# A change to a kernel

A Trainium2 kernel in raw Bass for eight cores. Each change is traced through the code before it is run; then its result is given, and at the end why.

## The inputs

From the reference program:

~~~python
D_MODEL = 1024
BATCH = 2
SEQ = 8192
DEPTH = 4
N_A = DEPTH // 2
N_B = DEPTH - N_A
POOL_WINDOWS = (2, 4, 8, 16)
POOL_GROUPS = len(POOL_WINDOWS)
GC = D_MODEL // POOL_GROUPS
HEAD_DIM = 64
N_HEADS = D_MODEL // HEAD_DIM
N_KV = max(1, N_HEADS // 8)
GROUP = N_HEADS // N_KV
WINDOW = 128
BLK = WINDOW
D_FF = 2816
CONV_W = 3
EPS = 1e-5
kernel_name = "yoco_pool_swa_sink_convffn"
def setup_inputs(seed: int = 0) -> dict:
    key = jax.random.key(seed)
    ks = jax.random.split(key, 20)
    f32 = jnp.float32
    nrm = lambda k, shp, s: jax.random.normal(k, shp, f32) * s
    KVW = 2 * N_KV * HEAD_DIM
    QW = N_HEADS * HEAD_DIM
    return {
        "x": nrm(ks[0], (BATCH, SEQ, D_MODEL), 1.0),
        "norm1_g": 1.0 + nrm(ks[1], (DEPTH, D_MODEL), 0.02),
        "norm2_g": 1.0 + nrm(ks[2], (DEPTH, D_MODEL), 0.02),
        "pool_w": nrm(ks[3], (N_A, POOL_GROUPS, GC, GC), GC ** -0.5),
        "pool_scale": 1.0 + nrm(ks[4], (N_A, D_MODEL), 0.02),
        "kv_norm_g": 1.0 + nrm(ks[5], (D_MODEL,), 0.02),
        "w_kv": nrm(ks[6], (D_MODEL, KVW), D_MODEL ** -0.5),
        "b_kv": nrm(ks[7], (KVW,), 0.02),
        "w_q": nrm(ks[8], (N_B, D_MODEL, QW), D_MODEL ** -0.5),
        "b_q": nrm(ks[9], (N_B, QW), 0.02),
        "sinks": nrm(ks[10], (N_B, N_HEADS), 1.0),
        "w_o": nrm(ks[11], (N_B, QW, D_MODEL), QW ** -0.5),
        "b_o": nrm(ks[12], (N_B, D_MODEL), 0.02),
        "ffn_up": nrm(ks[13], (DEPTH, D_MODEL, 2 * D_FF), D_MODEL ** -0.5),
        "ffn_conv_w": nrm(ks[14], (DEPTH, CONV_W, 2 * D_FF), CONV_W ** -0.5),
        "ffn_conv_b": nrm(ks[15], (DEPTH, 2 * D_FF), 0.02),
        "ffn_down": nrm(ks[16], (DEPTH, D_FF, D_MODEL), D_FF ** -0.5),
        "final_g": 1.0 + nrm(ks[17], (D_MODEL,), 0.02),
    }
~~~

## The kernel

This version passes the check below. Parts that the changes do not touch are left out, as marked.

~~~python
import numpy as np
from contextlib import ExitStack
import concourse.bass as bass
import concourse.mybir as mybir
from concourse.bass_utils import run_bass_kernel_spmd
F32 = mybir.dt.float32
BF16 = mybir.dt.bfloat16
AF = mybir.ActivationFunctionType
ALU = mybir.AluOpType
NCORES = 8
D = 1024
NCH = 8
SEQ = 8192
TOWN = 2048
HX = 168
TT = TOWN + HX
DFF = 2816
NFC = 22
DEPTH = 4
N_A = 2
EPS = 1e-5
KOFF = 132
ALLC = list(range(NCH))
NSLOT = 4
SLOT = 2816
FFN_TILES = [
    [(-150, 584), (584, 1316), (1316, 2048)],
    [(-132, 584), (584, 1316), (1316, 2048)],
    [(-2, 684), (684, 1366), (1366, 2048)],
# ... lines 30 to 38 stand in the diff
    ms = o0 - 2 if m == 0 else o0
    mid = (ms - (16 if m == 0 and l < N_A else 0) + e) // 4 * 2
# ... lines 41 to 80 left out
    col = np.arange(128)[None, :]
# ... lines 82 to 94 left out
        t0 = (core % 4) * TOWN
# ... lines 96 to 114 left out
        masks = np.zeros((128, 5, 128), np.float32)
# ... lines 116 to 124 left out
TILES = [(l, m) for l in range(DEPTH) for m in range(3)]
NT = len(TILES)
# ... lines 127 to 130 left out
        self.pre = pre
        self.f0 = f0
        self.rel = rel
# ... lines 134 to 139 left out
    def next(self, fills=1):
        p = self.k % self.n
        self.k += 1
        u = Use(p, self.rels[p], self.fills[p], self.rels[p] + 1)
        self.fills[p] += fills
        self.rels[p] += 1
        return u
class Tick:
    def __init__(self):
        self.n = 0
    def up(self):
        self.n += 1
        return self.n
def vblk(t):
    return (t + 128) // 128
def att_shape(l, m):
    q0, e = ATT_TILES[m]
    ms = FFN_TILES[l][0][0] - 2 if m == 0 else q0
    return q0, e, ms, q0 + 384
def units_of(l, m):
    q0, e, ms, mid = att_shape(l, m)
    return (["halo"] if m == 0 else []) + list(range(q0, e, 128))
# ... lines 162 to 175 stand in the diff
    us = units_of(l, m)
    q0, e, ms, mid = att_shape(l, m)
    ua = [u for u in us if u == "halo" or u < mid]
# ... lines 179 to 185 stand in the diff
        o = []
        if i >= begin:
            k = -(-len(todo) // (n + 4 - i))
# ... lines 189 to 202 stand in the diff
def weights_of(stage):
    kind, a, b = stage
# ... lines 205 to 216 stand in the diff
    tail = 1.2
# ... lines 218 to 230 left out
def build_program():
# ... lines 232 to 248 left out
    with ExitStack() as st:
        def sb(name, shape, dt):
            return st.enter_context(nc.sbuf_tensor(name, shape, dt))
        x_sb = sb("x_sb", [128, NCH, TT], F32)
        h = sb("h", [128, NCH, HW], BF16)
        G = sb("G", [128, NFC, WMAX], BF16)
        KT = sb("KT", [128, 2, TOWN + KOFF], BF16)
        V = sb("V", [128, 21 * 128], BF16)
# ... lines 257 to 264 stand in the diff
        carry1 = sb("carry1", [128, NCH, 16], BF16)
        carry2 = sb("carry2", [128, NCH, 2], BF16)
# ... lines 267 to 271 left out
        nmax = sb("nmax", [128, 2, 8], F32)
        den = sb("den", [128, 2, 8], F32)
# ... lines 274 to 276 left out
        masks = sb("masks_sb", [128, 5, 128], BF16)
        ones = sb("ones_sb", [128, 128], BF16)
        PS = st.enter_context(nc.psum_tensor("ps", [128, 4096], F32))
        hz = U[:, 0:NCH * (16 + hn1w)].rearrange("p (c t) -> p c t", c=NCH)
        hn1 = hz[:, :, 16:16 + hn1w]
        PO = NCH * (16 + hn1w)
# ... lines 283 to 290 stand in the diff
            return U[:, LO + i * SQN:LO + (i + 1) * SQN]
        def ft_sq(i):
            return FTh[:, i * 2 * FW:(i + 1) * 2 * FW]
        ebuf = [FTh[:, i * 1088:(i + 1) * 1088].rearrange("p (h k) -> p h k", h=8) for i in range(2)]
        ebuf.append(U[:, LO + 1600:LO + 2688].rearrange("p (h k) -> p h k", h=8))
# ... lines 296 to 304 stand in the diff
            return FT[:, (i % 5) * FW:(i % 5) * FW + FW]
        def vcol(name, i):
            o = vl[name] + i
            return vecs[:, o:o + 1]
        def pair(u, lo, hi, p0=0, p1=128):
            return PS[p0:p1, u.p * 1024 + lo:u.p * 1024 + hi]
        def bank(u, lo, hi):
            return PS[:, 3072 + u.p * 512 + lo:3072 + u.p * 512 + hi]
        def sem(name):
            return st.enter_context(nc.semaphore(name))
        full = [sem(f"pair_full{i}") for i in range(3)]
        free = [sem(f"pair_free{i}") for i in range(3)]
        dfull = [sem(f"bank_full{i}") for i in range(2)]
        dfree = [sem(f"bank_free{i}") for i in range(2)]
        wfull = [sem(f"w_loaded{i}") for i in range(NSLOT)]
        sfull = [sem(f"sw_loaded{i}") for i in range(2)]
# ... lines 321 to 327 left out
        ev = sem("up_copied")
        sil = sem("silu_made")
        sq = sem("squares_made")
        lnr = sem("ln_made")
        rr = sem("root_made")
# ... lines 333 to 344 stand in the diff
        mkd = sem("own_masked")
        ydn = sem("y_made")
        sqa = sem("squares_added")
        sqs = sem("squares_summed")
        mul = sem("gated")
# ... lines 350 to 352 left out
        def early_geo(t):
            l, m = TILES[t]
            if l < N_A:
                o0, e, ms, mid = tile_of(l, m)
                a = ms if m > 0 else ms - 16
                base = ms - 16
# ... lines 359 to 373 stand in the diff
# ... lines 374 to 387 left out
        def over(buf, nq, x):
            return flat(buf, nq)[:, x, :].rearrange("p (c q) -> p c q", c=4)
# ... lines 390 to 393 left out
        def _(e):
            P, B = Ring(3), Ring(2)
            wi, si, rt = Tick(), Tick(), Tick()
            def stats_part(dst, u, sem_full, v, n, i):
# ... lines 398 to 404 stand in the diff
                e.wait_ge(sqs, nss.up())
                e.matmul(dst, lhsT=ones[:], rhs=ssum[:, 0:n], start=True, stop=True).then_inc(sem_full[u.p], 1)
            def first_norm():
                base, a, mid, en = early_geo(0)
# ... lines 409 to 431 left out
            def half_stats(u, sqb, i, n):
                e.wait_ge(sq, nsq.up())
                stats_part(pair(u, 0, n), u, full, sqb, n, i)
            def pool(t):
# ... lines 436 to 460 left out
                e.wait_ge(free[uB.p], uB.pre)
# ... lines 462 to 464 left out
                half_stats(uB, ft_sq(3), 1, nB)
# ... lines 466 to 494 stand in the diff
                    u = P.next()
# ... lines 496 to 502 stand in the diff
                l, m = TILES[t]
# ... lines 504 to 517 stand in the diff
                        for hf, (o, n, col) in enumerate(((0, nA, 512 - nA), (nA, nB, 512))):
# ... lines 519 to 525 stand in the diff
                        c0, nq, ks, vb, vd = unit_parts(l, m, tr_u[1])
                        u = P.next()
                        e.wait_ge(free[u.p], u.pre)
                        nun.n += 1
                        e.wait_ge(nrm, nun.n)
# ... lines 531 to 567 left out
                    for dc in os_:
                        if dc == 0:
                            un = made[(1, mid - 128)]
                            e.wait_ge(dfree[un.p], un.rel)
# ... lines 572 to 574 left out
# ... lines 575 to 600 stand in the diff
                yield
            def o_group(s0, hf, dc, ms, mid, en):
                a, b = (ms, mid) if hf == 0 else (mid, en)
                s = s0[2 + dc // 4]
                wv = sw[s % 2][:].rearrange("p (k c) -> p k c", k=8)
                dl = dc % 4
                if hf == 0 and dl == 0:
                    e.wait_ge(sfull[s % 2], 16 * (s // 2 + 1))
                u = P.next()
                e.wait_ge(free[u.p], u.pre)
                for c in range(8):
                    z = e.matmul(pair(u, 0, b - a), lhsT=wv[:, c, dl * 128:(dl + 1) * 128], rhs=h[:, c, a - ms:b - ms], start=c == 0, stop=c == 7)
                z.then_inc(full[u.p], 1)
# ... lines 614 to 627 left out
            def up(t, side):
                l, m = TILES[t]
                o0, en, ms, mid = tile_of(l, m)
                base = o0 - 2
                nA, nB = mid - base, en - mid
                off = 512 - nA
                for j in range(NFC):
                    w = wi.up() - 1
                    uw = wr[w % NSLOT][:, 0:2048].rearrange("p (k g c) -> p k g c", k=8, g=2)
                    e.wait_ge(wfull[w % NSLOT], 16 * (w // NSLOT + 1))
                    for gv in range(2):
                        u = P.next()
                        e.wait_ge(free[u.p], u.pre)
                        for hf, (a, n, col) in enumerate(((0, nA, off), (nA, nB, 512))):
                            for k in range(8):
                                if j == 0 and gv == 0 and k < 7:
                                    e.wait_ge(hns, 14 * t + 7 * hf + k + 1)
                                if j == 0 and gv == 0 and k == 7:
                                    e.wait_ge(free[n2use[t][hf].p], n2use[t][hf].rel)
                                z = e.matmul(pair(u, col, col + n), lhsT=uw[:, k, gv, :], rhs=h[:, k, a:a + n], start=k == 0, stop=k == 7)
                        z.then_inc(full[u.p], 1)
                    for _ in range(early_steps(t, j)):
                        next(side, None)
            def down_group(dw, a, b, o0):
                n = b - a
                u = B.next()
                e.wait_ge(dfree[u.p], u.pre)
# ... lines 655 to 744 left out
        def _(e):
            P, B = Ring(3), Ring(2)
            nln, nun, nzr, nsa, ngx = Tick(), Tick(), Tick(), Tick(), Tick()
            def squares(buf, cs, t0, n):
                e.activation(out=buf[:, 0:4 * n].rearrange("p (c t) -> p c t", c=4), in_=x_sb[:, cs:cs + 4, t0 + HX:t0 + HX + n],
                             func=AF.Square).then_inc(sq, 1)
            def root(ps):
                e.activation(out=ps, in_=ps, func=AF.Ln, bias=epsc[:, 0:1]).then_inc(lnr, 1)
                e.wait_ge(lnr, nln.up())
                e.activation(out=ps, in_=ps, func=AF.Exp, scale=-0.5).then_inc(rr, 1)
# ... lines 755 to 796 left out
            def pool(t):
# ... lines 798 to 818 left out
                e.wait_ge(full[uA.p], uA.f0 + 2)
                root(pair(uA, 0, nA))
                e.wait_ge(full[uB.p], uB.f0 + 2)
                root(pair(uB, 0, nB))
# ... lines 823 to 856 stand in the diff
                j = l - N_A
# ... lines 858 to 860 left out
# ... lines 861 to 869 stand in the diff
                    if tr_u is not None:
                        c0, nq, ks, vb, vd = unit_parts(l, m, tr_u[1])
                        u = P.next()
                        if nun.n > 0:
                            e.wait_ge(mkp, nun.n)
# ... lines 875 to 888 left out
                    if sc_u is not None:
                        c0, nq, ks, vb, vd = unit_parts(l, m, sc_u[1])
                        if n_ == 0:
                            e.wait_ge(mul, NFC * t)
                        for ab in range(2):
                            u = P.next()
                            e.wait_ge(ngm, ngx.up())
# ... lines 896 to 904 stand in the diff
                for _ in range(2):
# ... lines 906 to 934 stand in the diff
                yield
            def final(i):
# ... lines 937 to 939 left out
                e.wait_ge(mul, NFC * (10 + i + 1))
# ... lines 941 to 1025 left out
                assert next(side, "end") == "end"
# ... lines 1027 to 1033 stand in the diff
            def early(t, joint):
                l, m = TILES[t]
                base, a, mid, en = early_geo(t)
                dst = hn1 if l < N_A else hna
# ... lines 1038 to 1047 left out
                for u, t0, n, r in ((uA, a, nA, bank(uA, 512 - nA, 512)), (uB, mid, nB, bank(uB, 0, nB))):
# ... lines 1049 to 1055 stand in the diff
                        k += 1
                        if joint and k not in (1, 4, 7, 10, 13, 16):
                            yield
                e.wait_ge(n1s, n1.n)
                e.wait_ge(dfree[uB.p], uB.rel)
                if l < N_A and m < 2:
                    e.tensor_copy(carry1[:], hn1[:, :, T - 16:T]).then_inc(car, 1)
                    cr.up()
                if l < N_A and m == 0:
                    o0, _, ms, _ = tile_of(l, m)
# ... lines 1066 to 1088 stand in the diff
                l, m = TILES[t]
                o0, en, ms, mid = tile_of(l, m)
                W = en - ms
                T = 16 + W
# ... lines 1093 to 1098 stand in the diff
                    win = 2 ** (c // 2 + 1)
# ... lines 1100 to 1131 left out
                for g in range(4):
# ... lines 1133 to 1139 left out
                    update(2 * g + 1, us[g][1])
# ... lines 1141 to 1165 stand in the diff
                for ts, b0 in v_allocs(i):
                    nb = len(ts)
                    u = P.next()
                    e.wait_ge(full[u.p], u.f0 + 1)
# ... lines 1170 to 1173 left out
            def attn(t):
# ... lines 1175 to 1179 left out
                def o_update(hf, dc, u):
                    a, b = (ms, mid) if hf == 0 else (mid, en)
                    xa = x_sb[:, dc, a + HX:b + HX]
                    e.wait_ge(full[u.p], u.f0 + 1)
# ... lines 1184 to 1192 stand in the diff
                    su = [P.next(), P.next()] if sc_u is not None else []
# ... lines 1194 to 1217 left out
                    if before is not None:
                        u, k, nq = before
# ... lines 1220 to 1237 stand in the diff
                    if m == 0 and os_ and os_[-1] == 7:
                        ap = x_sb[:, :, ms + HX:HX]
# ... lines 1240 to 1267 stand in the diff
                for c in ALLC:
                    xa = x_sb[:, c, t0 + HX:t0 + HX + n]
                    e.scalar_tensor_tensor(xa, xa, vcol("fing", c), pair(u, 0, n), ALU.mult, ALU.mult).then_inc(ydn, 1)
# ... lines 1271 to 1287 left out
            def up(t, side):
                l, m = TILES[t]
                o0, en, ms, mid = tile_of(l, m)
                W = en - o0
                nA = mid - o0 + 2
                off = 512 - nA
                cwb = l * 132
                for j in range(NFC):
                    for gv in range(2):
                        i = (NFC * t + j) * 2 + gv
                        fc = gv * NFC + j
                        u = P.next()
                        A = F_of(i)[:, 0:W]
                        e.wait_ge(ev, i + 1)
                        e.scalar_tensor_tensor(A, pair(u, off + 1, off + 1 + W), vcol("cw", cwb + 44 + fc), A, ALU.mult, ALU.add).then_inc(cv1, 1)
                        e.wait_ge(cv1, i + 1)
                        e.scalar_tensor_tensor(A, pair(u, off, off + W), vcol("cw", cwb + fc), A, ALU.mult, ALU.add).then_inc(free[u.p], 1)
                    for _ in range(early_steps(t, j)):
                        next(side, None)
# ... lines 1307 to 1374 left out
# ... lines 1375 to 1381 stand in the diff
                for dc in range(NCH if t < NT - 1 else NSLOT):
                    wplan.append((dr["w_down"][l, dc], 2816))
            splan.append((dr["w_pool"][0], 2048))
# ... lines 1385 to 1390 stand in the diff
                    elif kind == "attn":
# ... lines 1392 to 1400 left out
            def load_s(u=None):
# ... lines 1402 to 1405 left out
                ap, n = splan[i]
# ... lines 1407 to 1414 stand in the diff
                acc = sacc[:, :, 0:n]
                if nss.n > 0:
                    e.wait_ge(sqs, nss.n)
# ... lines 1418 to 1442 left out
            def pool(t):
# ... lines 1444 to 1455 left out
# ... lines 1456 to 1466 stand in the diff
# ... lines 1467 to 1469 left out
            def attn(t):
                l, m = TILES[t]
# ... lines 1472 to 1487 stand in the diff
                                                masks[:, 1, :].unsqueeze(1).to_broadcast([128, 8, 128]), ALU.mult)
                        else:
# ... lines 1490 to 1496 stand in the diff
                        k, nq = fresh
                        e.wait_ge(rcp, nrc.up())
                        p = ebuf[k % 3][0:nq, :, 0:128]
                        e.tensor_tensor(p, p, rden[0:nq, k % 2, :].unsqueeze(2).to_broadcast([nq, 8, 128]), ALU.mult).then_inc(nrm, 1)
# ... lines 1501 to 1511 left out
# ... lines 1512 to 1530 stand in the diff
# ... lines 1531 to 1556 left out
            for t in range(NT):
# ... lines 1558 to 1561 left out
                for j in range(NFC):
# ... lines 1563 to 1565 left out
                    e.wait_ge(sil, NFC * t + j + 1)
                    e.wait_ge(free[u.p], u.rel)
                    e.tensor_tensor(G[:, j, 0:W], F_of(i)[:, 0:W], F_of(i + 1)[:, 0:W], ALU.mult).then_inc(mul, 1)
# ... lines 1569 to 1574 stand in the diff
# ... lines 1575 to 1636 left out
        t0 = (core % 4) * TOWN
        out[b, t0:t0 + TOWN, :] = np.asarray(res.results[core]["yT"]).T
    return out
~~~

## The check

Each version is built for the chip and then run in the instruction-level simulator with its race detector on. The run must end, and the outputs must be finite and agree with the reference within bounds. A version can fail by a data race, a semaphore race, a deadlock, NaN or inf, wrong values, a read of memory that it has not written, or a refusal by the build. The simulator fills memory that was never written with NaN and refuses most reads of bytes that still belong to an earlier tile.

## Change 1, to the kernel above

~~~diff
--- before.py
+++ after.py
@@ -30,9 +30,10 @@
     [(0, 684), (684, 1366), (1366, 2048)],
 ]
 ATT_TILES = [(0, 768), (768, 1408), (1408, 2048)]
-KV_RANGES = [(-132, 512), (512, 1280), (1280, 2048)]
+KV_RANGES = [(-132, 768), (768, 1408), (1408, 2048)]
 WMAX = 736
 HW = 772
+AW = 900
 FW = 776
 def tile_of(l, m):
     o0, e = FFN_TILES[l][m]
@@ -162,14 +163,12 @@
 def side_stages(t):
     l, m = TILES[t]
     out = []
-    if l == 1 and m >= 1:
-        out.append(("kv", m - 1, 0))
-    if l == 2 and m == 0:
-        out.append(("kv", 2, 0))
     if l == 3 and m >= 1:
         out.append(("final", m - 1, 0))
     if t + 1 < NT:
         nl, nm = TILES[t + 1]
+        if nl == N_A:
+            out.append(("kv", nm, 0))
         out.append(("pool" if nl < N_A else "attn", nl, nm))
     return out
 def unit_steps(l, m):
@@ -179,7 +178,7 @@
     ub = [u for u in us if u not in ua]
     seq = [(g, u) for part in (ua, ub) for g in range(2) for u in part]
     n = len(seq)
-    steps = [(None, None, None, c, []) for c in range(5)]
+    steps = [(None, None, None, [c], []) for c in range(4)]
     begin = 2 * len(ua) + 4
     todo = list(range(8))
     for i in range(n + 4):
@@ -189,14 +188,14 @@
             o = [todo.pop(0) for _ in range(k)]
         def at(k):
             return seq[k] if 0 <= k < n else None
-        steps.append((at(i), at(i - 3), at(i - 4), 5 + i if i < 3 else None, o))
+        steps.append((at(i), at(i - 3), at(i - 4), ([4], [5], [6, 7])[i] if i < 3 else [], o))
     return steps
 def steps_of(stage):
     kind, a, b = stage
     if kind == "pool":
         return 13
     if kind == "kv":
-        return 7
+        return 2
     if kind == "final":
         return 5
     return len(unit_steps(a, b)) + 7
@@ -205,12 +204,12 @@
     if kind == "pool":
         return [0.0, 0.5, 0.5, 1.0, 1.0, 1.0, 1.0, 1.0, 1.0, 0.5, 1.3, 1.3, 1.4]
     if kind == "kv":
-        return [0.0, 1.0, 1.0, 1.0, 1.0, 0.0, 0.0]
+        return [0.0, 0.0]
     if kind == "final":
         return [0.0, 1.0, 1.0, 0.5, 0.5]
     out = []
-    for sc_u, tr_u, pr_u, qc, os_ in unit_steps(a, b):
-        out.append((0.0 if sc_u is None else 0.7) if qc is not None else 0.6 if os_ else 1.0)
+    for sc_u, tr_u, pr_u, qcs, os_ in unit_steps(a, b):
+        out.append((0.0 if sc_u is None else 0.7) if qcs else 0.6 if os_ else 1.0)
     return out + [0.3, 0.3, 0.4, 0.6, 0.8, 0.9, 1.0]
 def plan_of(t):
     ws = [w for s in side_stages(t) for w in weights_of(s)]
@@ -257,8 +256,8 @@
         wr = [sb(f"wr{i}", [128, SLOT], BF16) for i in range(NSLOT)]
         sw = [sb(f"sw{i}", [128, 4096], BF16) for i in range(2)]
         hn1w = 16 + WMAX
-        SQN = 4 * (HW // 2 + 2)
-        UB = NCH * HW + 2 * SQN
+        SQN = 4 * (AW // 2)
+        UB = NCH * AW + 2 * SQN
         U = sb("U", [128, UB], BF16)
         FT = sb("ft", [128, 5 * FW], F32)
         FTh = FT[:].bitcast(BF16)
@@ -283,8 +282,8 @@
         pfl = U[:, PO:PO + 4 * hn1w].bitcast(F32)
         psum = pfl[:, 0:hn1w]
         w2 = U[:, PO + 2 * hn1w:PO + 4 * hn1w].rearrange("p (c t) -> p c t", c=2)
-        hna = U[:, 0:NCH * HW].rearrange("p (c t) -> p c t", c=NCH)
-        LO = NCH * HW
+        hna = U[:, 0:NCH * AW].rearrange("p (c t) -> p c t", c=NCH)
+        LO = NCH * AW
         def pool_sq(i):
             return U[:, PO + i * 2 * hn1w:PO + (i + 1) * 2 * hn1w]
         def attn_sq(i):
@@ -296,9 +295,9 @@
         ptr = FTh[:, 2176:3200]
         ppr = [FTh[:, 3200 + i * 1024:4224 + i * 1024] for i in range(2)]
         pdi = [FTh[:, 5248 + i * 1024:6272 + i * 1024] for i in range(2)]
-        gfl = G[:, 19:22, :].rearrange("p f t -> p (f t)")
-        sacc = gfl[:, 0:1568].bitcast(F32).rearrange("p (c t) -> p c t", c=2)
-        ssum = gfl[:, 1568:1960]
+        gfl = G[:, 18:22, :].rearrange("p f t -> p (f t)")
+        sacc = gfl[:, 0:1800].bitcast(F32).rearrange("p (c t) -> p c t", c=2)
+        ssum = gfl[:, 1800:2250]
         def ft_sq_att(i):
             return U[:, i * 1552:(i + 1) * 1552]
         def F_of(i):
@@ -333,12 +332,14 @@
         cv1 = sem("conv_tap1")
         n1s = sem("norm1_made")
         hns = sem("norm2_made")
-        kvs = sem("kvnorm_made")
+        wsc = sem("weights_scaled")
+        wsq = sem("later_weights_scaled")
         car = sem("carry_moved")
         psm = sem("pool_sum")
         pds = sem("pool_difference")
         mrg = sem("blocks_merged")
         ngm = sem("maximum_made")
+        dsm = sem("denominator_summed")
         rcp = sem("denominator_inverse")
         nrm = sem("probabilities_made")
         mkp = sem("before_masked")
@@ -359,15 +360,16 @@
             else:
                 q0, e, ms, mid = att_shape(l, m)
                 a = base = ms
+                if l == N_A:
+                    a, e = KV_RANGES[m]
+                    base, mid = a, (a + e) // 4 * 2
             return base, a, mid, e
         def norm2_geo(t):
             l, m = TILES[t]
             o0, e, ms, mid = tile_of(l, m)
             return o0 - 2, ms, mid, e
-        def kv_geo(i):
-            a, b = KV_RANGES[i]
-            mid = (a // 128 * 128) + 384 if i else 252
-            return a, a, mid, b
+        def att_col(l, m):
+            return att_shape(l, m)[2] - (KV_RANGES[m][0] if l == N_A else att_shape(l, m)[2])
         def v_allocs(i):
             a, b = KV_RANGES[i]
             ts = list(range(max(a, -128), b, 128))
@@ -398,7 +400,7 @@
                 for c in range(4):
                     o = e.matmul(dst, lhsT=ones[:], rhs=v[:, c * n:(c + 1) * n], start=i == 0 and c == 0, stop=i == 1 and c == 3)
                 o.then_inc(sem_full[u.p], 1)
-            nsq, nun, npr = Tick(), Tick(), Tick()
+            nsq, nun, npr, nws = Tick(), Tick(), Tick(), Tick()
             n1use, n2use = {}, {}
             nss = Tick()
             def sum_stats(dst, u, sem_full, n):
@@ -466,29 +468,18 @@
                 yield
                 yield
             def kv(i):
-                a, _, mid, b = kv_geo(i)
-                nA, nB = mid - a, b - mid
+                a, b = KV_RANGES[i]
+                n1 = n1use[3 * N_A + i]
+                nA = (b - a) // 4 * 2
                 s = si.up() - 1
                 kvw = sw[s % 2][:, 0:2048].rearrange("p (k c) -> p k c", k=8)
-                uA, uB = P.next(2), P.next(2)
-                yield
-                e.wait_ge(free[uA.p], uA.pre)
-                half_stats(uA, ft_sq(0), 0, nA)
-                half_stats(uA, ft_sq(1), 1, nA)
-                yield
-                e.wait_ge(free[uB.p], uB.pre)
-                half_stats(uB, ft_sq(2), 0, nB)
-                half_stats(uB, ft_sq(3), 1, nB)
-                yield
-                yield
-                yield
-                e.wait_ge(sfull[s % 2], 16 * (s // 2 + 1))
+                e.wait_ge(wsc, nws.up())
                 u = P.next()
                 e.wait_ge(free[u.p], u.pre)
-                for hf, (o, n, col) in enumerate(((0, nA, 512 - nA), (nA, nB, 512))):
-                    e.wait_ge(free[(uA, uB)[hf].p], (uA, uB)[hf].rel)
+                for hf, (o, n, col) in enumerate(((0, nA, 512 - nA), (nA, b - a - nA, 512))):
+                    e.wait_ge(dfree[n1[hf].p], n1[hf].rel)
                     for k in range(8):
-                        z = e.matmul(pair(u, col, col + n), lhsT=kvw[:, k, 0:128], rhs=h[:, k, o:o + n], start=k == 0, stop=k == 7)
+                        z = e.matmul(pair(u, col, col + n), lhsT=kvw[:, k, 0:128], rhs=hna[:, k, o:o + n], start=k == 0, stop=k == 7)
                 z.then_inc(full[u.p], 1)
                 yield
                 for ts, b0 in v_allocs(i):
@@ -496,7 +487,7 @@
                     e.wait_ge(free[u.p], u.pre)
                     for q, t0 in enumerate(ts):
                         for k in range(8):
-                            z = e.matmul(pair(u, q * 128, (q + 1) * 128), lhsT=h[:, k, t0 - a:t0 - a + 128], rhs=kvw[:, k, 128:256], start=k == 0, stop=k == 7)
+                            z = e.matmul(pair(u, q * 128, (q + 1) * 128), lhsT=hna[:, k, t0 - a:t0 - a + 128], rhs=kvw[:, k, 128:256], start=k == 0, stop=k == 7)
                     z.then_inc(full[u.p], 1)
                 yield
             def attn(t):
@@ -504,14 +495,19 @@
                 q0, en, ms, mid = att_shape(l, m)
                 nA, nB = mid - ms, en - mid
                 s0 = [si.up() - 1 for _ in range(4)]
+                ac = att_col(l, m)
                 qrel, made = {}, {}
                 nT = nO = 0
-                for sc_u, tr_u, pr_u, qc, os_ in unit_steps(l, m):
-                    if qc is not None:
+                for sc_u, tr_u, pr_u, qcs, os_ in unit_steps(l, m):
+                    for qc in qcs:
                         s = s0[qc // 4]
                         wv = sw[s % 2][:].rearrange("p (k c) -> p k c", k=8)
                         cl = qc % 4
-                        if cl == 0:
+                        if qc == 0 and l == N_A:
+                            e.wait_ge(wsc, nws.up())
+                        elif qc == 4 and l == N_A:
+                            e.wait_ge(wsq, m + 1)
+                        elif cl == 0:
                             e.wait_ge(sfull[s % 2], 16 * (s // 2 + 1))
                         u = P.next()
                         e.wait_ge(free[u.p], u.pre)
@@ -519,7 +515,7 @@
                             if qc == 0:
                                 e.wait_ge(dfree[n1use[t][hf].p], n1use[t][hf].rel)
                             for k in range(8):
-                                z = e.matmul(pair(u, col, col + n), lhsT=wv[:, k, cl * 128:(cl + 1) * 128], rhs=hna[:, k, o:o + n], start=k == 0, stop=k == 7)
+                                z = e.matmul(pair(u, col, col + n), lhsT=wv[:, k, cl * 128:(cl + 1) * 128], rhs=hna[:, k, ac + o:ac + o + n], start=k == 0, stop=k == 7)
                         z.then_inc(full[u.p], 1)
                         qrel[qc] = u
                     if tr_u is not None:
@@ -575,26 +571,26 @@
                 e.wait_ge(dfree[lastu.p], lastu.rel)
                 b2, a2, mid2, e2 = norm2_geo(t)
                 n2A, n2B = mid2 - a2, e2 - mid2
-                o_group(s0, 1, 0, ms, mid, en)
-                o_group(s0, 1, 1, ms, mid, en)
-                yield
-                o_group(s0, 1, 2, ms, mid, en)
-                o_group(s0, 1, 3, ms, mid, en)
+                for dc in (0, 1):
+                    o_group(s0, 1, dc, ms, mid, en)
+                yield
+                for dc in (2, 3):
+                    o_group(s0, 1, dc, ms, mid, en)
+                yield
+                for dc in (4, 5):
+                    o_group(s0, 1, dc, ms, mid, en)
                 uA = P.next(2)
                 e.wait_ge(free[uA.p], uA.pre)
                 half_stats(uA, ft_sq_att(0), 0, n2A)
                 half_stats(uA, ft_sq_att(1), 1, n2A)
                 yield
-                o_group(s0, 1, 4, ms, mid, en)
-                o_group(s0, 1, 5, ms, mid, en)
-                yield
-                o_group(s0, 1, 6, ms, mid, en)
-                o_group(s0, 1, 7, ms, mid, en)
+                for dc in (6, 7):
+                    o_group(s0, 1, dc, ms, mid, en)
+                yield
                 yield
                 uB = P.next(2)
                 e.wait_ge(free[uB.p], uB.pre)
                 half_stats(uB, ft_sq_att(2), 0, n2B)
-                yield
                 half_stats(uB, ft_sq_att(3), 1, n2B)
                 n2use[t] = (uA, uB)
                 yield
@@ -823,34 +819,18 @@
                 yield
                 yield
             def kv(i):
-                a, _, mid, b = kv_geo(i)
-                nA, nB = mid - a, b - mid
-                uA, uB = P.next(2), P.next(2)
-                e.wait_ge(mul, NFC * ((4, 5, 6)[i] + 1))
-                squares(ft_sq(0), 0, a, nA)
-                squares(ft_sq(1), 4, a, nA)
-                yield
-                squares(ft_sq(2), 0, mid, nB)
-                squares(ft_sq(3), 4, mid, nB)
-                yield
-                e.wait_ge(full[uA.p], uA.f0 + 2)
-                root(pair(uA, 0, nA))
-                yield
-                e.wait_ge(full[uB.p], uB.f0 + 2)
-                root(pair(uB, 0, nB))
-                yield
-                yield
+                a, b = KV_RANGES[i]
+                nA = (b - a) // 4 * 2
                 u = P.next()
                 e.wait_ge(full[u.p], u.f0 + 1)
                 for g in range(2):
                     for x in range(2):
-                        z = e.activation(out=KT[64 * x:64 * x + 64, g, a + KOFF:b + KOFF], in_=pair(u, 512 - nA, 512 + nB, 64 * g, 64 * g + 64),
+                        z = e.activation(out=KT[64 * x:64 * x + 64, g, a + KOFF:b + KOFF], in_=pair(u, 512 - nA, 512 - nA + b - a, 64 * g, 64 * g + 64),
                                          func=AF.Identity, bias=vecs[64 * g:64 * g + 64, vl["bk"]:vl["bk"] + 1], scale=0.125)
                 z.then_inc(free[u.p], 1)
                 yield
                 for _ in v_allocs(i):
-                    u = P.next()
-                e.wait_ge(full[u.p], u.f0 + 1)
+                    P.next()
                 yield
             def attn(t):
                 l, m = TILES[t]
@@ -861,9 +841,10 @@
                 b2, a2, mid2, e2 = norm2_geo(t)
                 n2A, n2B = mid2 - a2, e2 - mid2
                 upd = []
+                early_sq = False
                 n_ = nT = 0
-                for sc_u, tr_u, pr_u, qc, os_ in unit_steps(l, m):
-                    if qc is not None:
+                for sc_u, tr_u, pr_u, qcs, os_ in unit_steps(l, m):
+                    for qc in qcs:
                         u = P.next()
                         e.wait_ge(full[u.p], u.f0 + 1)
                         e.activation(out=h[:, qc, 0:W], in_=pair(u, 512 - nA, 512 + nB), func=AF.Identity, bias=vcol("bq", j * 8 + qc)).then_inc(free[u.p], 1)
@@ -896,9 +877,13 @@
                             for k in range(4):
                                 i = 4 * ab + k
                                 z = e.activation(out=ebuf[n_ % 3][0:nq, i, 0:129], in_=heads(u, nq)[:, k, 0:129], func=AF.Exp,
-                                                 bias=nmax[0:nq, n_ % 2, i:i + 1], accum_out=den[0:nq, n_ % 2, i:i + 1])
+                                                 bias=nmax[0:nq, n_ % 2, i:i + 1], accum_out=den[0:nq, n_ % 2, i:i + 1] if ab == 0 else None)
                             z.then_inc(free[u.p], 1)
                         n_ += 1
+                    if m > 0 and not early_sq and len(upd) >= 4:
+                        early_sq = True
+                        e.wait_ge(free[upd[3].p], upd[3].rel)
+                        squares(ft_sq_att(0), 0, a2, n2A)
                     for dc in os_:
                         upd.append(P.next())
                     yield
@@ -906,29 +891,30 @@
                     upd.append(P.next())
                 if m == 0:
                     e.wait_ge(zro, nzr.up())
-                e.wait_ge(free[upd[3].p], upd[3].rel)
-                squares(ft_sq_att(0), 0, a2, n2A)
+                if not early_sq:
+                    e.wait_ge(free[upd[3].p], upd[3].rel)
+                    squares(ft_sq_att(0), 0, a2, n2A)
                 e.wait_ge(free[upd[7].p], upd[7].rel)
                 squares(ft_sq_att(1), 4, a2, n2A)
+                yield
+                for _ in range(2):
+                    upd.append(P.next())
                 yield
                 for _ in range(2):
                     upd.append(P.next())
                 uA = P.next(2)
+                e.wait_ge(free[upd[11].p], upd[11].rel)
+                squares(ft_sq_att(2), 0, mid2, n2B)
+                e.wait_ge(full[uA.p], uA.f0 + 2)
+                root(pair(uA, 0, n2A))
                 yield
                 for _ in range(2):
                     upd.append(P.next())
-                e.wait_ge(full[uA.p], uA.f0 + 2)
-                root(pair(uA, 0, n2A))
-                yield
-                for _ in range(2):
-                    upd.append(P.next())
-                e.wait_ge(free[upd[11].p], upd[11].rel)
-                squares(ft_sq_att(2), 0, mid2, n2B)
-                yield
-                uB = P.next(2)
+                yield
                 e.wait_ge(free[upd[15].p], upd[15].rel)
                 squares(ft_sq_att(3), 4, mid2, n2B)
                 yield
+                uB = P.next(2)
                 e.wait_ge(full[uB.p], uB.f0 + 2)
                 root(pair(uB, 0, n2B))
                 yield
@@ -1027,7 +1013,7 @@
         @block.vector
         def _(e):
             P, B = Ring(3), Ring(2)
-            nrr, n1, hn, cr, ps_, nrc, nmg = Tick(), Tick(), Tick(), Tick(), Tick(), Tick(), Tick()
+            nrr, n1, hn, cr, ps_, nrc, nmg, ns = Tick(), Tick(), Tick(), Tick(), Tick(), Tick(), Tick(), Tick()
             nd = Tick()
             def apply(dst, t0, n, gname, gi, c, r):
                 return e.scalar_tensor_tensor(dst, x_sb[:, c, t0 + HX:t0 + HX + n], vcol(gname, gi + c), r, ALU.mult, ALU.mult)
@@ -1049,7 +1035,10 @@
                     if u is uA or not joint:
                         e.wait_ge(rr, nrr.up())
                     for c in ALLC:
-                        z = apply(dst[:, c, t0 - base:t0 - base + n], t0, n, "n1g", l * 8, c, r)
+                        if l == N_A:
+                            z = e.tensor_tensor(dst[:, c, t0 - base:t0 - base + n], x_sb[:, c, t0 + HX:t0 + HX + n], r, ALU.mult)
+                        else:
+                            z = apply(dst[:, c, t0 - base:t0 - base + n], t0, n, "n1g", l * 8, c, r)
                         if c < 7:
                             n1.up()
                         z.then_inc(n1s if c < 7 else dfree[u.p], 1)
@@ -1066,23 +1055,24 @@
                     e.tensor_copy(h16[:], hn1[:, :, 16 - ms:32 - ms]).then_inc(car, 1)
                     cr.up()
                 yield
-            def half_norm(t, hf, u):
+            def half_norm(t, hf, u, ps, done, cs=ALLC):
                 l, m = TILES[t]
                 base, a, mid, en = norm2_geo(t)
                 t0, t1 = ((a, mid), (mid, en))[hf]
                 n = t1 - t0
-                if hf == 0 and m > 0:
-                    e.tensor_copy(h[:, :, 0:2], carry2[:]).then_inc(car, 1)
-                    e.wait_ge(car, cr.up())
-                e.wait_ge(rr, nrr.up())
-                for c in ALLC:
-                    z = apply(h[:, c, t0 - base:t0 - base + n], t0, n, "n2g", l * 8, c, pair(u, 0, n))
-                    z.then_inc(hns if c < 7 else free[u.p], 1)
+                if cs[0] == 0:
+                    if hf == 0 and m > 0:
+                        e.tensor_copy(h[:, :, 0:2], carry2[:]).then_inc(car, 1)
+                        e.wait_ge(car, cr.up())
+                    e.wait_ge(rr, nrr.up())
+                for c in cs:
+                    z = apply(h[:, c, t0 - base:t0 - base + n], t0, n, "n2g", l * 8, c, ps)
+                    z.then_inc(hns if c < 7 else done[u.p], 1)
                     if c < 7:
                         hn.up()
-                if hf == 1 and m < 2:
+                if hf == 1 and m < 2 and cs[-1] == 7:
                     e.wait_ge(hns, hn.n)
-                    e.wait_ge(free[u.p], u.rel)
+                    e.wait_ge(done[u.p], u.rel)
                     e.tensor_copy(carry2[:], h[:, :, en - base - 2:en - base]).then_inc(car, 1)
                     e.wait_ge(car, cr.up())
             def pool(t):
@@ -1093,6 +1083,7 @@
                 z0 = 16 - ms
                 nA, nB = mid - ms, en - mid
                 us = []
+                ns.up()
                 def sums(c):
                     src = hn1[:, c, :]
                     io = rl["invcnt"] + c * 16
@@ -1141,25 +1132,12 @@
                     yield
                 uA, uB = P.next(2), P.next(2)
                 yield
-                half_norm(t, 0, uA)
-                yield
-                half_norm(t, 1, uB)
+                half_norm(t, 0, uA, pair(uA, 0, nA), free)
+                yield
+                half_norm(t, 1, uB, pair(uB, 0, nB), free)
                 yield
             def kv(i):
-                a, _, mid, b = kv_geo(i)
-                nA, nB = mid - a, b - mid
-                uA, uB = P.next(2), P.next(2)
-                yield
-                yield
-                e.wait_ge(rr, nrr.up())
-                for c in ALLC:
-                    apply(h[:, c, 0:nA], a, nA, "kvg", 0, c, pair(uA, 0, nA)).then_inc(kvs if c < 7 else free[uA.p], 1)
-                yield
-                e.wait_ge(rr, nrr.up())
-                for c in ALLC:
-                    apply(h[:, c, nA:nA + nB], mid, nB, "kvg", 0, c, pair(uB, 0, nB)).then_inc(kvs if c < 7 else free[uB.p], 1)
-                yield
-                yield
+                ns.up()
                 P.next()
                 yield
                 bvv = reps[:, rl["bv"]:rl["bv"] + 128]
@@ -1184,9 +1162,16 @@
                     e.scalar_tensor_tensor(xa, pair(u, 0, b - a), vcol("bo", j * 8 + dc), xa, ALU.add, ALU.add).then_inc(free[u.p], 1)
                 if t == 6:
                     e.wait_ge(cmask, 16)
-                for sc_u, tr_u, pr_u, qc, os_ in unit_steps(l, m):
-                    if qc is not None:
+                for sc_u, tr_u, pr_u, qcs, os_ in unit_steps(l, m):
+                    for qc in qcs:
                         P.next()
+                        if qc == 3 and l == N_A:
+                            s = ns.n + 1
+                            w = sw[s % 2][:].rearrange("p (k c) -> p k c", k=8)
+                            e.wait_ge(sfull[s % 2], 16 * (s // 2 + 1))
+                            for k in range(8):
+                                z = e.tensor_scalar(w[:, k, :], w[:, k, :], vcol("n1g", 8 * l + k), None, ALU.mult)
+                            z.then_inc(wsq, 1)
                     tu = P.next() if tr_u is not None else None
                     if pr_u is not None:
                         B.next()
@@ -1220,18 +1205,22 @@
                         if nrc.n >= 2:
                             e.wait_ge(nrm, nrc.n - 1)
                         e.wait_ge(free[u.p], u.rel)
+                        e.tensor_reduce(den[0:nq, k, 4:8], ebuf[(n_ - 1 - (sc_u is not None)) % 3][0:nq, 4:8, 0:129], mybir.AxisListType.X, ALU.add).then_inc(dsm, 1)
+                        e.wait_ge(dsm, nrc.n + 1)
                         e.reciprocal(rden[0:nq, k, :], den[0:nq, k, :]).then_inc(rcp, 1)
                         nrc.n += 1
                     if tu is not None:
                         c0, nq, ks, vb, vd = unit_parts(l, m, tr_u[1])
                         e.wait_ge(free[tu.p], tu.rel)
-                        if nq == 128:
-                            z = e.tensor_tensor(ppr[nT % 2].rearrange("p (c q) -> p c q", c=8), ptr.rearrange("p (c q) -> p c q", c=8),
-                                                masks[:, 0, :].unsqueeze(1).to_broadcast([128, 8, 128]), ALU.mult)
-                        else:
-                            for x in range(2):
-                                z = e.tensor_tensor(over(ppr[nT % 2], nq, x), over(ptr, nq, x), masks[:, 0, 0:nq].unsqueeze(1).to_broadcast([128, 4, nq]), ALU.mult)
-                        z.then_inc(mkp, 1)
+                        own = [(pdi, 1, mkd)] if sc_u is None else []
+                        for buf, k, s in [(ppr, 0, mkp)] + own:
+                            if nq == 128:
+                                z = e.tensor_tensor(buf[nT % 2].rearrange("p (c q) -> p c q", c=8), ptr.rearrange("p (c q) -> p c q", c=8),
+                                                    masks[:, k, :].unsqueeze(1).to_broadcast([128, 8, 128]), ALU.mult)
+                            else:
+                                for x in range(2):
+                                    z = e.tensor_tensor(over(buf[nT % 2], nq, x), over(ptr, nq, x), masks[:, k, 0:nq].unsqueeze(1).to_broadcast([128, 4, nq]), ALU.mult)
+                            z.then_inc(s, 1)
                         nT += 1
                     for dc, u in zip(os_, ous):
                         o_update(0, dc, u)
@@ -1240,28 +1229,21 @@
                         e.wait_ge(free[ous[-1].p], ous[-1].rel)
                         e.tensor_scalar(ap, ap, vcol("flag", 0), None, ALU.mult).then_inc(zro, 1)
                     yield
-                ou = [P.next(), P.next()]
-                for k in range(2):
-                    o_update(1, k, ou[k])
-                yield
-                ou = [P.next(), P.next()]
-                uA = P.next(2)
-                for k in range(2):
-                    o_update(1, 2 + k, ou[k])
-                yield
-                ou = [P.next(), P.next()]
-                for k in range(2):
-                    o_update(1, 4 + k, ou[k])
-                half_norm(t, 0, uA)
-                yield
-                ou = [P.next(), P.next()]
-                for k in range(2):
-                    o_update(1, 6 + k, ou[k])
+                ns.n += 4
+                base, a2, mid2, e2 = norm2_geo(t)
+                for i in range(4):
+                    ou = [P.next(), P.next()]
+                    if i == 2:
+                        uA = P.next(2)
+                    for k in range(2):
+                        o_update(1, 2 * i + k, ou[k])
+                    if i >= 2:
+                        half_norm(t, 0, uA, pair(uA, 0, mid2 - a2), free, ALLC[4 * i - 8:4 * i - 4])
+                    yield
                 yield
                 uB = P.next(2)
                 yield
-                yield
-                half_norm(t, 1, uB)
+                half_norm(t, 1, uB, pair(uB, 0, e2 - mid2), free)
                 yield
             def scale_out(t0, n, u):
                 e.wait_ge(rr, nrr.up())
@@ -1375,7 +1357,7 @@
         @block.gpsimd
         def _(e):
             P, B = Ring(3), Ring(2)
-            wplan, splan = [], []
+            wplan, splan, scaled = [], [], []
             for t, (l, m) in enumerate(TILES):
                 for j in range(NFC):
                     wplan.append((dr["w_up"][l, j], 2048))
@@ -1385,6 +1367,7 @@
             for t in range(NT):
                 for kind, a, b in side_stages(t):
                     if kind == "kv":
+                        scaled += [len(splan), len(splan) + 1]
                         splan.append((dr["w_kvl"], 2048))
                     elif kind == "pool":
                         splan.append((dr["w_pool"][a], 2048))
@@ -1407,8 +1390,18 @@
                 if u is not None:
                     e.wait_ge(full[u.p], u.f0 + 1)
                 e.dma_start(out=sw[i % 2][:, 0:n], in_=ap).then_inc(sfull[i % 2], 16)
-            nsq, nad, nss, nrc = Tick(), Tick(), Tick(), Tick()
+            nsq, nad, nss, nrc, nsc = Tick(), Tick(), Tick(), Tick(), Tick()
             held = []
+            def scale_w(k, n, gname, gi):
+                i = nsc.n // 8
+                nsc.up()
+                s = scaled[i]
+                w = sw[s % 2][:, 0:n].rearrange("p (k c) -> p k c", k=8)
+                if k == 0:
+                    e.wait_ge(sfull[s % 2], 16 * (s // 2 + 1))
+                z = e.tensor_scalar(w[:, k, :], w[:, k, :], vcol(gname, gi + k), None, ALU.mult)
+                if k == 7:
+                    z.then_inc(wsc, 1)
             def sum_squares(q0, q1, n, read):
                 v0 = q0[:, 0:4 * n].rearrange("p (c t) -> p c t", c=4)
                 v1 = q1[:, 0:4 * n].rearrange("p (c t) -> p c t", c=4)
@@ -1456,11 +1449,6 @@
                 yield
                 yield
             def kv(i):
-                P.next(2)
-                P.next(2)
-                nsq.n += 4
-                for _ in range(5):
-                    yield
                 P.next()
                 yield
                 for _ in v_allocs(i):
@@ -1472,16 +1460,17 @@
                 held = []
                 n_ = nT = 0
                 fresh = None
-                for sc_u, tr_u, pr_u, qc, os_ in unit_steps(l, m):
+                for sc_u, tr_u, pr_u, qcs, os_ in unit_steps(l, m):
                     if held:
                         load_s(held.pop())
-                    if qc is not None:
+                    for qc in qcs:
                         u = P.next()
                         if qc % 4 == 3:
                             held.append(u)
                     if tr_u is not None:
                         c0, nq, ks, vb, vd = unit_parts(l, m, tr_u[1])
                         u = P.next()
+                    if tr_u is not None and sc_u is not None:
                         e.wait_ge(free[u.p], u.rel)
                         if nq == 128:
                             z = e.tensor_tensor(pdi[nT % 2].rearrange("p (c q) -> p c q", c=8), ptr.rearrange("p (c q) -> p c q", c=8),
@@ -1490,7 +1479,7 @@
                             for x in range(2):
                                 z = e.tensor_tensor(over(pdi[nT % 2], nq, x), over(ptr, nq, x), masks[:, 1, 0:nq].unsqueeze(1).to_broadcast([128, 4, nq]), ALU.mult)
                         z.then_inc(mkd, 1)
-                        nT += 1
+                    nT += tr_u is not None
                     if pr_u is not None:
                         B.next()
                     if fresh is not None:
@@ -1512,19 +1501,19 @@
                 yield
                 P.next()
                 u = P.next()
-                P.next(2)
                 yield
                 load_s(u)
                 P.next()
                 P.next()
+                P.next(2)
                 yield
                 P.next()
                 u = P.next()
                 yield
                 load_s(u)
+                yield
                 P.next(2)
                 nsq.n += 4
-                yield
                 yield
                 yield
             def final(i):
@@ -1569,6 +1558,9 @@
                     load_w()
                     for _ in range(early_steps(t, j)):
                         next(ear, None)
+                    if t + 1 < NT and TILES[t + 1][0] == N_A and 8 <= j < 20:
+                        for k in ((2 * j - 16, 2 * j - 15) if j < 12 else (j - 12,)):
+                            scale_w(k, *((2048, "kvg", 0) if j < 12 else (4096, "n1g", 8 * N_A)))
                     if t == 0 and j == 2:
                         e.dma_start(out=masks[:], in_=dr["masks"]).then_inc(cmask, 16)
                     if t == NT - 1 and j in (3, 7, 11, 15):
~~~

### Trace

1. Hunks in order.
- `KV_RANGES` now equals the attention tiles plus 132 halo columns; `AW = 900` is new.
- `side_stages` puts kv `nm` directly before attention `(2, nm)`. `unit_steps` has 4 lead steps, and Q chunks become lists.
- `steps_of`/`weights_of`: kv drops to 2 steps.
- `U`, `hna`, `LO`, `SQN` grow; `sacc`/`ssum` move to G rows 18 to 21.
- Semaphores: `kvs` goes; `wsc`, `wsq`, `dsm` come.
- `early_geo` covers the KV range for l = 2; `att_col` is new.
- PE: kv and Q read `hna`; the tail is reordered.
- ACT: kv loses squares and roots; there is an early square; `accum_out` only for `ab == 0`.
- DVE: l = 2 norm has no gain; `half_norm` can be split; q1 scaling, a `tensor_reduce`, and own masks in the last steps.
- GpSimd: scales kv and q0 weights; skips some own masks; tail order follows.

2. Do the halves agree? kv 0 is (-132, 768). `early_geo` gives mid = 636//4*2 = 318, so nA = 450 and nB = 450. kv has 900//4*2 = 450. For (768, 1408), mid = 1088 and both have 320; for (1408, 2048) again 320. A 450-column fp32 half fits one bank of 512. K uses pair columns 62 to 962. `hna` row = 900 and V's last block reads 772 to 900. `att_col` is -4 + 132 = 128 for m = 0, and Q reads 128 to 900; for m = 1, 2 it is 0. In range.

3. Is `x_sb` at the right layer in the early norm? During t = 5, layer 1's last tile changes 1316 upward, while kv 0 needs up to 768. During t = 6, kv 1 needs 768 to 1408; layer 2's tile 0 attention ended at 768 and its down covers up to 684. The same holds for 1408 upward. K and V are made from layer-1 output in every case.

4. Q half 0 reads into norm half B (-4 to 384 against 318), yet it waits only for its own half's bank. The kv matmuls stand earlier in PE order and wait `dfree[n1[hf].p]` for both halves; that closes it.

5. Weight slots. Pools take indices 0 to 5, kv 6, q0 7, q1 8, o 9 and 10, then kv 11. `scaled += [len(splan), len(splan) + 1]` gives 6, 7, 11, 12, 16, 17. `scale_w` runs k = 0..7 for j = 8..11 (kv), then j = 12..19 (q0), so `wsc` reaches 1 and 2; PE waits 1 in kv and 2 at qc 0. DVE: `ns` is 7 after six pools and a kv, so q1 = 8 and the wait is 16*5 = 80, slot 0's fifth load. After `ns.n += 4` and the next kv it is 12, so q1 = 13. PE's `wsq >= m + 1` matches one increment per tile. Loads 11 and 12 are issued in the attention tail, before the next up, so `scale_w` waits on loads already issued. The gain index is the contraction chunk k with d on partitions, as the algebra asks.

6. Operands: `tensor_scalar` on SBUF bf16 with a per-partition column on GpSimd is SBUF only. The l = 2 `tensor_tensor` has one PSUM input, r, which the Trainium skill's PSUM page allows (at most one). Legal.

7. Ring order in the tail. PE: o0 o1 | o2 o3 | o4 o5 uA | o6 o7 | none | uB. ACT: `upd` 8, 9 | 10, 11 | 12, 13, uA | 14, 15 | none | uB. DVE and GpSimd give the same order. Could uA, held across a yield, starve o6? The order is o4, o5, uA, o6, so o6 takes o4's pair, freed by DVE's update before it waits `rr`. `down_group` takes from B, so no P use comes between. uB takes uA's pair, and `half_norm` finishes chunks 4 to 7 in step 4. No cycle.

8. `half_norm` half 0 writes `h` while o6 and o7 still read it. For (2, 0) it writes columns 0 to 344 and o_group half 1 reads 388 to 772; for m = 1 writes reach 342 and reads start at 384. Disjoint.

9. Early square, m > 0: it reads chunks 0 to 3 over a2..mid2, 684 to 1024 for m = 1. `upd[3]` covers up to 1152, so the data is final. It writes U[0:1552]; PE's last `hna` reads precede score matmuls ACT has already awaited. The second square needs half-1 chunks 0 to 3, and `upd[11]` is exactly dc 3.

10. `mkd` now has two incrementing engines. Can DVE's increment for unit n-3 overtake GpSimd's for n-4? DVE waits `free[tu.p]`, ACT's copy into the single buffer `ptr`. ACT's printed wait there is `mkp`; the matching `mkd` wait would be in left-out lines 875 to 888, needed already because GpSimd reads `ptr`. The printed lines do not show it, so this stays a residual doubt. `nT` advances on both engines.

11. Denominator: heads 4 to 7 are summed from `ebuf[(n_ - 1 - (sc_u is not None)) % 3]` after ACT's free, bf16 input to fp32 output, with `dsm >= nrc.n + 1` before the reciprocal. GpSimd normalises in place only after `rcp`, so the sum sees raw exponentials. The index assumes `n_` has advanced by then; those lines are left out.

12. `sacc` 1800 plus `ssum` 450 is 2250 of 2944. Row 18 is now used, so the statistics must end before j = 18; `early_steps` is left out. `attn_sq(0)` reaches LO + 1800, over `ebuf[2]`, only for (2, 0), where a pool tile came before.

13. Space: printed tensors are 70912 (x_sb), 12352 (h), 32384 (G), 8720 (KT), 5376 (V), 22528 (wr), 16384 (sw), 15520 (FT), 21600 (U), and 1952 small ones, total 207728 of about 212992 bytes. `vecs`, `reps` and others are not printed, so the sum cannot be closed. U grew by 3040; a refusal is possible.

14. The printed lines hold together. The riskiest new access is PE's read of scaled weights without its own load wait, closed by `z.then_inc(wsc, 1)` and `e.wait_ge(wsc, nws.up())` for kv and q0, and by `z.then_inc(wsq, 1)` and `e.wait_ge(wsq, m + 1)` for q1. Remaining doubts are the space total and the two writers of `mkd`. The forecast is a pass.

Verdict before the run: it passes the check (chance of passing: 71 in 100).

### Result

The version passed the check.

## Why change 1 passed

A near version failed with a semaphore race:

~~~text
SemaphoreRace: DVE (I-24137) increments semaphore 146:weights_scaled from 2 to 3 and is not ordered after PE (I-7237)'s wait for it >= 2, which can be met by Pool (I-28044) (incremented it to 2) and also by this update: on hardware the wait may pass after either.
~~~

From that version to this one (the hunks that bear on the fault; 8 others are left out):

~~~diff
--- before.py
+++ after.py
@@ -334,4 +334,5 @@
         hns = sem("norm2_made")
         wsc = sem("weights_scaled")
+        wsq = sem("later_weights_scaled")
         car = sem("carry_moved")
         psm = sem("pool_sum")
@@ -503,6 +504,8 @@
                         wv = sw[s % 2][:].rearrange("p (k c) -> p k c", k=8)
                         cl = qc % 4
-                        if cl == 0 and l == N_A:
+                        if qc == 0 and l == N_A:
                             e.wait_ge(wsc, nws.up())
+                        elif qc == 4 and l == N_A:
+                            e.wait_ge(wsq, m + 1)
                         elif cl == 0:
                             e.wait_ge(sfull[s % 2], 16 * (s // 2 + 1))
@@ -1171,5 +1172,5 @@
                             for k in range(8):
                                 z = e.tensor_scalar(w[:, k, :], w[:, k, :], vcol("n1g", 8 * l + k), None, ALU.mult)
-                            z.then_inc(wsc, 1)
+                            z.then_inc(wsq, 1)
                     tu = P.next() if tr_u is not None else None
                     if pr_u is not None:
~~~

The easiest break is the count that tells PE its weights are scaled. Two engines scale for layer 2: Pool does kv and q0 and bumps `wsc`; DVE does q1 when `qc == 3 and l == N_A`. DVE's `P.next()` waits on nothing, and its scaling waits only on `sfull`, so the printed code does not tie q1's scaling to PE's earlier wait for q0.

The near version ended DVE's scaling with `z.then_inc(wsc, 1)`, and PE's wait at every `cl == 0` took the next count of `wsc`. The message shows the result: DVE's increment from 2 to 3 is not ordered after PE's wait for 2, which Pool's increment or this one can meet. If kv plus q1 made 2 before q0 was finished, PE could read q0 weights not yet scaled; no run shows that effect on a chip, and the printed lines do not show it to be likely, since Pool scales q0 during the up phase, before its own steps of the attention stage.

Here `wsq = sem("later_weights_scaled")`, `e.wait_ge(wsq, m + 1)` and `z.then_inc(wsq, 1)` give DVE its own semaphore, so `wsc` rises in Pool's program order alone. The next tile's scaling waits on `sfull` for loads 11 to 13, the first two issued in the attention tail after `full[u.p]` of o-projections that PE runs after those waits. The rule comes from the message. A simulator pass settles nothing about the chip.

The trace in hindsight. The forecast was right. Step 5 with step 14 decided it, matching each wait to its increment; the reason for two semaphores was never stated, and the two-writer question was put only to `mkd`. Step 9 is false twice. "It writes U[0:1552]": the square fills 4 * 340 = 1360 columns of that slice. "The second square needs half-1 chunks 0 to 3": the second, `ft_sq_att(1)`, takes chunks 4 to 7 of half 0 and waits `upd[7]`; `upd[11]` guards the third, `ft_sq_att(2)`. Steps 10, 11 and 12 rested on left-out lines, and step 13's total was open. The pass settles, for the simulator, the two writers of `mkd`, the `ebuf` index and the use of G row 18, and, for the build, the space.

To carry over. When a change lets a second engine scale weights that a consumer awaits, check that its increment is ordered after the consumer's earlier waits on the same semaphore or after the increments that those waits counted, or that it has a semaphore of its own.
